# Ordering the scalar engine's split of the first weight unit against its two half-unit loads

A Trainium2 kernel in raw Bass, reviewed for correctness before it was run.

## The reference

~~~python
import math
import jax, jax.numpy as jnp
from jax import lax
import numpy as np
D_MODEL = 1024
BATCH = 1
SEQ = 256
DEPTH = 2
HEAD_DIM = 64
N_HEADS_SB = 8
N_HEADS_MOBA = 8
W_SB = N_HEADS_SB * HEAD_DIM
W_MOBA = N_HEADS_MOBA * HEAD_DIM
N_BRANCH = 2
IN_COLS = 3 * W_SB + 3 * W_MOBA + N_BRANCH * D_MODEL
SB_Q_BLOCK = 128
MOBA_BLOCK = 256
MOBA_TOPK = 3
MOBA_Q_CHUNK = 16
REL_BUCKETS = 32
REL_MAX_DIST = 128
D_FF = 3584
N_EXPERTS = 8
TOP_K = 2
D_FF_EXPERT = 3584
N_DENSE = (DEPTH + 1) // 2
N_MOE = DEPTH // 2
N_MOD = 6
EPS = 1e-6
NEG_INF = -1e30
kernel_name = 'hybrid_stickbreak_moba_moe_block'
def rms_norm(x, g):
    xf = x.astype(jnp.float32)
    y = xf * lax.rsqrt(jnp.mean(xf * xf, axis=-1, keepdims=True) + EPS)
    return (y * g.astype(jnp.float32)).astype(x.dtype)
def rel_bucket(dist):
    max_exact = REL_BUCKETS // 2
    n = jnp.maximum(dist, 0)
    nf = jnp.maximum(n, 1).astype(jnp.float32)
    large = max_exact + (jnp.log(nf / max_exact) / math.log(REL_MAX_DIST / max_exact)
                         * (REL_BUCKETS - max_exact)).astype(jnp.int32)
    large = jnp.minimum(large, REL_BUCKETS - 1)
    return jnp.where(n < max_exact, n, large)
def stick_breaking_attention(q, k, v):
    B, H, S, Dh = q.shape
    nq = S // SB_Q_BLOCK
    scale = Dh ** -0.5
    kpos = jnp.arange(S)
    qb = q.reshape(B, H, nq, SB_Q_BLOCK, Dh).transpose(2, 0, 1, 3, 4)
    def block(args):
        i, qi = args
        qpos = i * SB_Q_BLOCK + jnp.arange(SB_Q_BLOCK)
        z = jnp.einsum('bhqd,bhkd->bhqk', qi, k).astype(jnp.float32) * scale
        mask = kpos[None, :] < qpos[:, None]
        log_1m = jnp.where(mask, -jax.nn.softplus(z), 0.0)
        suffix = lax.cumsum(log_1m, axis=3, reverse=True) - log_1m
        att = jnp.where(mask, jnp.exp(jax.nn.log_sigmoid(z) + suffix), 0.0)
        return jnp.einsum('bhqk,bhkd->bhqd', att.astype(v.dtype), v)
    out = lax.map(block, (jnp.arange(nq), qb))
    return out.transpose(1, 2, 0, 3, 4).reshape(B, H, S, Dh)
def moba_attention(q, k, v, rel_bias):
    B, H, S, Dh = q.shape
    nb = -(-S // MOBA_BLOCK)
    sp = nb * MOBA_BLOCK
    pad = ((0, 0), (0, 0), (0, sp - S), (0, 0))
    kp = jnp.pad(k, pad)
    vp = jnp.pad(v, pad)
    kblk = kp.reshape(B, H, nb, MOBA_BLOCK, Dh)
    vblk = vp.reshape(B, H, nb, MOBA_BLOCK, Dh)
    kmean = jnp.mean(kblk, axis=3)
    n_sel = min(MOBA_TOPK, nb)
    scale = Dh ** -0.5
    nc = S // MOBA_Q_CHUNK
    qc = q.reshape(B, H, nc, MOBA_Q_CHUNK, Dh).transpose(2, 0, 1, 3, 4)
    bidx = jnp.arange(B)[:, None, None, None]
    hidx = jnp.arange(H)[None, :, None, None]
    hidx5 = jnp.arange(H)[None, :, None, None, None]
    blk_off = jnp.arange(MOBA_BLOCK)
    bias_t = rel_bias.T
    def chunk(args):
        i, qi = args
        qpos = i * MOBA_Q_CHUNK + jnp.arange(MOBA_Q_CHUNK)
        own = (i * MOBA_Q_CHUNK) // MOBA_BLOCK
        gate = jnp.einsum('bhqd,bhnd->bhqn', qi, kmean).astype(jnp.float32)
        gate = jnp.where(jnp.arange(nb) < own, gate, NEG_INF)
        _, sel = lax.top_k(gate, n_sel)
        sel_valid = sel < own
        ks = kblk[bidx, hidx, sel]
        vs = vblk[bidx, hidx, sel]
        s_sel = jnp.einsum('bhqd,bhqnkd->bhqnk', qi, ks).astype(jnp.float32) * scale
        spos_sel = sel[..., None] * MOBA_BLOCK + blk_off
        bias_sel = bias_t[hidx5, rel_bucket(qpos[:, None, None] - spos_sel)]
        s_sel = jnp.where(sel_valid[..., None], s_sel + bias_sel.astype(jnp.float32), NEG_INF)
        ko = lax.dynamic_slice_in_dim(kp, own * MOBA_BLOCK, MOBA_BLOCK, axis=2)
        vo = lax.dynamic_slice_in_dim(vp, own * MOBA_BLOCK, MOBA_BLOCK, axis=2)
        s_own = jnp.einsum('bhqd,bhkd->bhqk', qi, ko).astype(jnp.float32) * scale
        dist = qpos[:, None] - (own * MOBA_BLOCK + blk_off)[None, :]
        bias_own = bias_t[:, rel_bucket(dist)]
        s_own = jnp.where(dist >= 0, s_own + bias_own.astype(jnp.float32), NEG_INF)
        logits = jnp.concatenate([s_sel.reshape(B, H, MOBA_Q_CHUNK, n_sel * MOBA_BLOCK), s_own], axis=-1)
        p = jax.nn.softmax(logits, axis=-1).astype(v.dtype)
        p_sel = p[..., :n_sel * MOBA_BLOCK].reshape(B, H, MOBA_Q_CHUNK, n_sel, MOBA_BLOCK)
        p_own = p[..., n_sel * MOBA_BLOCK:]
        return (jnp.einsum('bhqnk,bhqnkd->bhqd', p_sel, vs)
                + jnp.einsum('bhqk,bhkd->bhqd', p_own, vo))
    out = lax.map(chunk, (jnp.arange(nc), qc))
    return out.transpose(1, 2, 0, 3, 4).reshape(B, H, S, Dh)
def hybrid_mixer(h, w_in, w_proj_sb, w_proj_moba, w_out, rel_bias):
    B, S, _ = h.shape
    proj = h @ w_in
    qkv_sb, qkv_moba, gates = jnp.split(proj, [3 * W_SB, 3 * W_SB + 3 * W_MOBA], axis=-1)
    def heads(t, nh):
        return t.reshape(B, S, 3, nh, HEAD_DIM).transpose(2, 0, 3, 1, 4)
    q_a, k_a, v_a = heads(qkv_sb, N_HEADS_SB)
    o_a = stick_breaking_attention(q_a, k_a, v_a)
    o_a = o_a.transpose(0, 2, 1, 3).reshape(B, S, W_SB) @ w_proj_sb
    q_b, k_b, v_b = heads(qkv_moba, N_HEADS_MOBA)
    o_b = moba_attention(q_b, k_b, v_b, rel_bias)
    o_b = o_b.transpose(0, 2, 1, 3).reshape(B, S, W_MOBA) @ w_proj_moba
    g_a, g_b = jnp.split(gates, 2, axis=-1)
    merged = jax.nn.sigmoid(g_a) * o_a + jax.nn.sigmoid(g_b) * o_b
    return merged @ w_out
def swiglu(h, w1, w3, w2):
    return (jax.nn.silu(h @ w1) * (h @ w3)) @ w2
def moe_swiglu(h, w_router, w1, w3, w2):
    logits = (h @ w_router).astype(jnp.float32)
    top_v, top_i = lax.top_k(logits, TOP_K)
    top_w = jax.nn.softmax(top_v, axis=-1)
    combine = jnp.sum(jax.nn.one_hot(top_i, N_EXPERTS, dtype=jnp.float32) * top_w[..., None], axis=-2)
    combine = combine.astype(h.dtype)
    out = jnp.zeros_like(h)
    for e in range(N_EXPERTS):
        out = out + combine[..., e:e + 1] * swiglu(h, w1[e], w3[e], w2[e])
    return out
def modulate_in(x, g_pre, shift, scale):
    return rms_norm(x, g_pre) * (1 + scale[:, None, :]) + shift[:, None, :]
def residual_out(x, y, g_post, gate):
    return x + gate[:, None, :] * rms_norm(y, g_post)
def setup_inputs(seed: int = 0) -> dict:
    key = jax.random.key(seed)
    ks = jax.random.split(key, 20)
    f32 = jnp.float32
    def w(k, shape, fan_in, mult=1.0):
        return jax.random.normal(k, shape, f32) * (mult * fan_in ** -0.5)
    def gain(k, shape):
        return 1.0 + 0.05 * jax.random.normal(k, shape, f32)
    return {
        'x': jax.random.normal(ks[0], (BATCH, SEQ, D_MODEL), f32),
        'c': jax.random.normal(ks[1], (BATCH, D_MODEL), f32),
        'w_mod': w(ks[2], (DEPTH, D_MODEL, N_MOD * D_MODEL), D_MODEL, 0.5),
        'b_mod': 0.01 * jax.random.normal(ks[3], (DEPTH, N_MOD * D_MODEL), f32),
        'g_mix_pre': gain(ks[4], (DEPTH, D_MODEL)),
        'g_mix_post': gain(ks[5], (DEPTH, D_MODEL)),
        'g_ffn_pre': gain(ks[6], (DEPTH, D_MODEL)),
        'g_ffn_post': gain(ks[7], (DEPTH, D_MODEL)),
        'w_in': w(ks[8], (DEPTH, D_MODEL, IN_COLS), D_MODEL),
        'w_proj_sb': w(ks[9], (DEPTH, W_SB, D_MODEL), W_SB),
        'w_proj_moba': w(ks[10], (DEPTH, W_MOBA, D_MODEL), W_MOBA),
        'w_out': w(ks[11], (DEPTH, D_MODEL, D_MODEL), D_MODEL),
        'rel_bias': 0.5 * jax.random.normal(ks[12], (REL_BUCKETS, N_HEADS_MOBA), f32),
        'w1_dense': w(ks[13], (N_DENSE, D_MODEL, D_FF), D_MODEL),
        'w3_dense': w(ks[14], (N_DENSE, D_MODEL, D_FF), D_MODEL),
        'w2_dense': w(ks[15], (N_DENSE, D_FF, D_MODEL), D_FF),
        'w_router': w(ks[16], (N_MOE, D_MODEL, N_EXPERTS), D_MODEL),
        'w1_moe': w(ks[17], (N_MOE, N_EXPERTS, D_MODEL, D_FF_EXPERT), D_MODEL),
        'w3_moe': w(ks[18], (N_MOE, N_EXPERTS, D_MODEL, D_FF_EXPERT), D_MODEL),
        'w2_moe': w(ks[19], (N_MOE, N_EXPERTS, D_FF_EXPERT, D_MODEL), D_FF_EXPERT),
    }
def reference(x, c, w_mod, b_mod, g_mix_pre, g_mix_post, g_ffn_pre, g_ffn_post, w_in, w_proj_sb,
              w_proj_moba, w_out, rel_bias, w1_dense, w3_dense, w2_dense, w_router, w1_moe, w3_moe,
              w2_moe):
    cond = jax.nn.silu(c)
    for l in range(DEPTH):
        mod = cond @ w_mod[l] + b_mod[l]
        sh_mix, sc_mix, gt_mix, sh_ffn, sc_ffn, gt_ffn = jnp.split(mod, N_MOD, axis=-1)
        h = modulate_in(x, g_mix_pre[l], sh_mix, sc_mix)
        y = hybrid_mixer(h, w_in[l], w_proj_sb[l], w_proj_moba[l], w_out[l], rel_bias)
        x = residual_out(x, y, g_mix_post[l], gt_mix)
        h = modulate_in(x, g_ffn_pre[l], sh_ffn, sc_ffn)
        if l % 2 == 0:
            y = swiglu(h, w1_dense[l // 2], w3_dense[l // 2], w2_dense[l // 2])
        else:
            y = moe_swiglu(h, w_router[l // 2], w1_moe[l // 2], w3_moe[l // 2], w2_moe[l // 2])
        x = residual_out(x, y, g_ffn_post[l], gt_ffn)
    return x
_drawn_inputs = setup_inputs
def setup_inputs(seed=0):
    import zlib
    import numpy as np
    out = dict(_drawn_inputs(seed))
    spreads = {}
    factors = {}
    for name, (base, spread) in spreads.items():
        noise = np.random.default_rng([zlib.crc32(name.encode()), seed]).standard_normal(out[name].shape)
        drawn = base * np.exp(spread * noise) if base else spread * noise
        out[name] = __import__('jax').numpy.asarray(drawn.astype(out[name].dtype))
    for name, factor in factors.items():
        out[name] = (out[name] * factor).astype(out[name].dtype)
    return out
~~~

## The kernel before

This version failed with a data race:

~~~text
RaceCondition: Single-core race (core 0)
READ(raw) without proper synchronization with prior op WRITE(raw) that updates raw_full1 to 16, but this READ only waited on raw_full1 >= 0. The prior op is SDMA packets on HWDGE queue of SP (qSPDynamicHW) engines 0,1,2,3,4,5,6,7,8,9,10,11,12,13,14,15 (#6 on engine 0).
Prior Instruction I-58 :  SP DMACopy out=[dt.float32@raw_set+3072:[[12288, 128], [1, 1024]]] in=[dt.float32@in_w_pre_moe_set+1024:[[2048, 128], [1, 1024]]] queue=qSPDynamicHW mode=Copy oob_is_err=True cce_op=AluOpType.bypass single_packet=False ant_dge_precooked=True  update:S[raw_full1]+=16
Current Instruction I-988 : ACT Activation out=[dt.float32r@whi_set+1024:[[6144, 128], [1, 1024]]] in=[dt.float32@raw_set+3072:[[12288, 128], [1, 1024]], 0, 1, 0] func=ActivationFunctionType.Copy  update:S[hi_done]++1
~~~

Parts that the change does not touch are left out, as marked.

~~~python
from contextlib import ExitStack
import concourse.bass as bass
from concourse import mybir
F32 = mybir.dt.float32
F32R = mybir.dt.float32r
I32 = mybir.dt.int32
ALU = mybir.AluOpType
ACT = mybir.ActivationFunctionType
AX = mybir.AxisListType.X
P = 128
D = 1024
KC = D // P
S = 256
C = S // P
DH = 64
HEADS = 8
DEPTH = 2
NB = 512
UNIT = 2048
FF = 3584
FBLK = FF // NB
E = 8
EXTRA = 3
ITEMS = E + EXTRA
BUCKETS = 32
BLK = 10
MIX_UNITS = 28
FFN_UNITS = 6 * FBLK
RAW = 6
SPLIT = 3
LEAD = 2
MODS = 48
FIRST = 8
MOD_UNITS = DEPTH * MODS // 2
EPS = 1e-6
NEG = -1e30
DIST = S + P - 1
# ... lines 38 to 41 left out
FFN_BASE = [0, 2 * FBLK]
WHOLE = (FFN0, MIX1)
# ... lines 44 to 59 left out
MOD_COLUMNS = _mod_columns()
RING = _ring()
RING_POS = {entry: pos for pos, entry in enumerate(RING)}
MODS_AFTER = {s: [] for s in range(MOE0)}
# ... lines 64 to 66 left out
def build(nc, x_d, c_d, mod_units, b_mod, g_rows, pre_units,
          rel_bias, w_router, moe_units, onehot_d, dist_scratch, xn_rows, y_rows, out_d):
    with ExitStack() as ctx:
        def sb(name, shape, dt=F32):
            return ctx.enter_context(nc.sbuf_tensor(name, shape, dt))
        def sem(name):
            return ctx.enter_context(nc.semaphore(name))
# ... lines 74 to 130 left out
        A = sb("A", [P, KC])
# ... lines 132 to 158 left out
        ps = ctx.enter_context(nc.psum_tensor("ps", [P, 8, NB], F32))
# ... lines 160 to 162 left out
        def expert_hidden(b):
# ... lines 164 to 166 left out
            return ohi[:, ks, 0:P], olo[:, ks, 0:P]
        raw_full = [sem(f"raw_full{i}") for i in range(RAW)]
        hi_done = sem("hi_done")
        lo_done = sem("lo_done")
# ... lines 171 to 260 left out
        rexp_in = sem("rexp_in")
        rexp = sem("rexp")
        mem_done = sem("mem_done")
        pos_done = sem("pos_done")
        ctl_done = sem("ctl_done")
        cur_done = sem("cur_done")
        gat_done = sem("gat_done")
        gath_done = sem("gath_done")
        tokid_set = sem("tokid_set")
        rows_out = sem("rows_out")
        rows_in = sem("rows_in")
        idx_ps = sem("idx_ps")
        idx_sb = sem("idx_sb")
        h32e_done = sem("h32e_done")
        ehi_done = sem("ehi_done")
        elo_done = sem("elo_done")
        yg_done = sem("yg_done")
        yrow_done = sem("yrow_done")
        yrow_free = sem("yrow_free")
        pair_done = sem("pair_done")
        spare_set = sem("spare_set")
        first_in = sem("first_in")
        second_in = [sem(f"second_in{c}") for c in range(C)]
        ysum_done = sem("ysum_done")
        zero_set = sem("zero_set")
        zero_out = sem("zero_out")
        gatT_ps = sem("gatT_ps")
        gatT_sb = sem("gatT_sb")
        yhi_done = sem("yhi_done")
        ylo_done = sem("ylo_done")
        comb_ps = sem("comb_ps")
        comb_add = sem("comb_add")
        wcur_done = sem("wcur_done")
        drained = sem("drained")
        def place(s):
            return RING_POS[("unit", s)] if s < MOE0 else s + MOD_UNITS
        def dma_value(s, r):
            return 16 * (place(s) // RAW + 1) + r * 16
        def slot(s):
            return place(s) % RAW
        def number(s, r):
            return s + r * 6
        def splits(s, r=0):
            return number(s, r) - sum(w < s for w in WHOLE)
        def home(s):
            return splits(s) % SPLIT
        def freed(s, r=0):
            return number(s, r) - SPLIT + (0 if any(s - SPLIT <= w < s for w in WHOLE) else 1)
        def wait_at_least(eng, semaphore, value):
            if not isinstance(value, int) or value > 0:
                eng.wait_ge(semaphore, value)
        def split_hi(act, s, r=0, halves=(0, 1)):
            if 0 in halves:
                act.wait_ge(raw_full[slot(s)], dma_value(s, r))
                wait_at_least(act, unit_used, freed(s, r))
            for h in halves:
                part = slice(h * D, (h + 1) * D)
                nc.scalar.activation(whi[:, home(s), part], raw[:, slot(s), part], ACT.Copy).then_inc(hi_done, 1)
        def split_lo(dve, s, r=0, halves=(0, 1)):
            if 0 in halves:
                wait_at_least(dve, unit_used, freed(s, r))
            for h in halves:
                part = slice(h * D, (h + 1) * D)
                dve.wait_ge(hi_done, splits(s, r) * 2 + (h + 1))
                nc.vector.tensor_tensor(wlo[:, home(s), part], raw[:, slot(s), part],
                                        whi[:, home(s), part].bitcast(F32), ALU.subtract).then_inc(lo_done, 1)
        def mod_columns(dve, i):
            pos = RING_POS[("mod", i)]
            dve.wait_ge(raw_full[pos % RAW], 16 * (pos // RAW + 1))
            for n, m in enumerate(MOD_COLUMNS[i]):
                tile = raw[:, pos % RAW, n * D:(n + 1) * D]
                nc.vector.scalar_tensor_tensor(tile, tile, 1.0, condb[:], ALU.mult, ALU.mult,
                                               accum_out=modT[:, m:m + 1]).then_inc(mod_done, 1)
        def stream_lo(dve, s):
            split_lo(dve, s)
            for i in MODS_AFTER[s]:
                mod_columns(dve, i)
        G_PRE = [0, 32, 8, 40]
        G_POST = [16, 48, 24, 56]
        SH = [0, 24, 48, 72]
        SC = [8, 32, 56, 80]
        GT = [16, 40, 64, 88]
        SH_SC_UNITS = [8, 20, 32, 48]
        GT_UNITS = [12, 24, 36, 40]
        GATE_BANK = [0, None, 0, 6]
        AB = [0, 8, 9, 10]
        HI = [0, 8, 12]
        NEXT = [None, FFN0, MIX1, MOE0]
        BLOCK0 = MOE0 - 2
        T_BANK = [None, (6, 4), (6, 4), (6, 0)]
        MERGE_BANK = [(0, 2, 4, 0), (2, 0, 4, 0)]
        Y_BANK = [(2, 4, 3, 5), (4, 5, 0, 1), (2, 4, 3, 5)]
        ORDER = [list(range(BLK)), [2, 6, 0, 1, 3, 4, 5, 7, 8, 9]]
        NEED = [[3, 4, 4, 4, 5, 5, 5, 5], [4, 4, 4, 4, 6, 6, 6, 6]]
        STEP_AT = [16, 19, 22, 25, 28, 31, 33, 36, 38, 41]
        def y_product(eng, q, i):
            if i < (3 if q == 1 else 2):
                eng.wait_ge(yh_done, [0, 2, 5][q] + i + 1)
            else:
                eng.wait_ge(unit_used, NEXT[q + 1] - 3 + i)
        block = ctx.enter_context(nc.Block())
        @block.sync
        def _(sp):
            def load(s, r, src):
                sp.wait_ge(lo_done, splits(s, r) * 2 - (2 * RAW - 2))
                sp.dma_start(raw[:, slot(s), :], src).then_inc(raw_full[slot(s)], 16)
            sp.dma_start(gate[0:1, :], c_d).then_inc(cond_in, 16)
            for c in range(C):
                sp.dma_start(x[:, c, :], x_d[0, c * P:(c + 1) * P, :]).then_inc(x_in[c], 16)
            for pos, (kind, n) in enumerate(RING):
                if pos >= RAW:
                    was, m = RING[pos - RAW]
                    if was == "unit" and m in WHOLE:
                        sp.wait_ge(unit_used, m + 1)
                    elif was == "unit":
                        sp.wait_ge(lo_done, 2 * splits(m) + 2)
                    else:
                        sp.wait_ge(mod_done, 2 * m + 2)
                src = pre_units[n] if kind == "unit" else mod_units[n]
                if pos < 2:
                    sp.dma_start(raw[:, pos, 0:D], src[:, 0:D]).then_inc(unit0_in if pos else mod0_in, 16)
                    sp.dma_start(raw[:, pos, D:UNIT], src[:, D:UNIT]).then_inc(raw_full[pos], 16)
                else:
                    sp.dma_start(raw[:, pos % RAW, :], src).then_inc(raw_full[pos % RAW], 16)
                if pos == 7:
                    sp.wait_ge(dist_sb, 1)
                    sp.dma_start(dist_scratch[:, 0:DIST], distb[:, 0:DIST]).then_inc(dist_out, 16)
                if pos == 24:
                    sp.dma_start(wr[:], w_router[0].rearrange("(k p) e -> p k e", p=P)).then_inc(wr_in, 16)
                if pos == 11:
                    sp.wait_ge(dist_out, 16)
                    sp.dma_start(bias[:], bass.AP(dist_scratch.tensor, 0, [[1, P], [384, HEADS], [1, S]]))\
                        .then_inc(bias_in, 16)
            def load_block(item, e, b):
                for j in range(6):
                    load(BLOCK0 + 6 + j, item * FBLK + b, moe_units[e * FFN_UNITS + b * 6 + (4 + j)])
            def store_rows(p):
                sp.wait_ge(zero_out, 16)
                sp.wait_ge(yrow_done, p * 2 + 2)
                sp.dma_start(y_rows.rearrange("(i p) d -> i p d", p=P)[p], yrow).then_inc(yrow_free, 16)
            def load_later_blocks(item, e, p=None):
                for b in range(2):
                    load_block(item, e, b)
                if p is not None:
                    store_rows(p)
                with sp.Fori(2, FBLK - 1) as b:
                    load_block(item, e, b)
            def load_down(item, prev, first):
                for j in range(2):
                    load(BLOCK0 + first + j, item * FBLK, moe_units[prev * FFN_UNITS + (FFN_UNITS - 2 + j)])
            def load_item(item, e, prev, p):
                for j in range(4):
                    load(BLOCK0 + j, item * FBLK, moe_units[e * FFN_UNITS + j])
                load_down(item, prev, 4)
                load_later_blocks(item, e, p)
            for j in range(4):
                load(MOE0 + j, 0, moe_units[j])
            load_later_blocks(0, 0)
            sp.wait_ge(ctl_done, 1)
            more = sp.value_load(ctli[0:1, 1:2], min_val=E - 1, max_val=ITEMS - 1)
            with sp.Fori(0, more) as p:
                prev = sp.value_load(ctli[0:1, bass.ds(p + 2, 1)], min_val=0, max_val=E - 1)
                e = sp.value_load(ctli[0:1, bass.ds(p + 3, 1)], min_val=0, max_val=E - 1)
                load_item(p + 1, e, prev, p)
            last = sp.value_load(ctli[0:1, bass.ds(more + 2, 1)], min_val=0, max_val=E - 1)
            load_down(more + 1, last, 0)
            sp.wait_ge(x_done, C * 3 + 1)
            sp.dma_start(out_d[0, 0:P, :], x[:, 0, :]).then_inc(x_out, 16)
            for half in range(2):
                cols = slice(half * NB, (half + 1) * NB)
                sp.wait_ge(x_done, C * 3 + half + 2)
                sp.dma_start(out_d[0, P:S, cols], x[:, 1, cols]).then_inc(x_out, 16)
            sp.wait_ge(x_out, 48)
        @block.scalar
        def _(act):
            def first_norm():
                act.wait_ge(sq1_done, 2)
                act.wait_ge(sq_done, 1)
                act.wait_ge(sqx1_done, 1)
                def x_transposed(i):
                    c, half = divmod(i, 2)
                    act.wait_ge(xT_done, i + 1)
                    nc.scalar.activation(h32[:, 4 * half:4 * half + 4, c * P:(c + 1) * P],
                                         bank[2 * half + c].rearrange("p (k t) -> p k t", k=4), ACT.Copy).then_inc(xT_sb, 1)
                def first_hidden(k):
                    act.wait_ge(ab_done, k + 1)
                    nc.scalar.activation(hhi[:, k, :], h32[:, k, :], ACT.Identity, scale=A[:, k:k + 1],
                                         bias=modT[:, k:k + 1]).then_inc(hhi_done, 1)
                def quarter(n, done):
                    part = slice(n * NB, (n + 1) * NB)
                    nc.scalar.activation(whi[:, home(0), part], raw[:, slot(0), part], ACT.Copy).then_inc(done, 1)
                for i in range(2):
                    x_transposed(i)
                act.wait_ge(unit0_in, 16)
                quarter(0, quarter_hi)
                x_transposed(2)
                act.wait_ge(xT_sb, 3)
                first_hidden(0)
                quarter(1, hi_done)
                x_transposed(3)
                split_hi(act, 0, halves=(1,))
                act.wait_ge(xT_sb, 4)
                for k in range(1, KC):
                    split_hi(act, k)
                    first_hidden(k)
                    if k > 1:
                        act.wait_ge(hlo_done, k - 1)
                    nc.scalar.activation(eb[:, k % 2, 0:S], h32[:, k, :], ACT.Identity, scale=A[:, k:k + 1],
                                         bias=modT[:, k:k + 1]).then_inc(eb_done, 1)
            def square_y(q, i):
                c, half = divmod(i, 2)
                cols = slice(half * NB, (half + 1) * NB)
                if q == 1:
                    act.wait_ge(yadd_done, 4 * (FBLK - 1) + i + 1)
                else:
                    y_product(act, q, i)
                if i == 0:
                    act.wait_ge(rstd_done, C * (q + 1))
                    act.wait_ge(at_done, 16 * (q // 2 + 1))
                if 4 * q + i:
                    act.wait_ge(ysq_done, 4 * q + i)
                scr = eb[:].rearrange("p a n -> p (a n)")[:, 0:NB]
                nc.scalar.activation(scr, yacc[:, c, cols] if q == 1 else bank[Y_BANK[q][i]], ACT.Square,
                                     scale=1.0 / 32, accum_out=ss[:, i:i + 1]).then_inc(ysq_done, 1)
            def square_x(n, c):
                act.wait_ge(x_done, C * (n - 1) + c + 1)
                act.wait_ge(sq_done, C * (n - 1) + c + 1)
                scr = at2[:].rearrange("p a b n -> p (a b n)")[:, 0:D]
                nc.scalar.activation(scr, x[:, c, :], ACT.Square, scale=1.0 / 32, accum_out=ss[:, 4 + c:5 + c])\
                    .then_inc(sq_done, 1)
            def hidden_a(n, c):
                act.wait_ge(xT_done, 4 * n + 2 * c + 1)
                if n == 3:
                    nc.scalar.activation(h32[:, 0:4, c * P:(c + 1) * P],
                                         bank[T_BANK[n][c]].rearrange("p (k t) -> p k t", k=4), ACT.Copy).then_inc(h32a, 4)
                    return
                if c == 0:
                    act.wait_ge(ab_done, AB[n] + 1)
                for k in range(4):
                    nc.scalar.activation(h32[:, k, c * P:(c + 1) * P], bank[T_BANK[n][c]][:, k * P:(k + 1) * P],
                                         ACT.Identity, scale=A[:, k:k + 1],
                                         bias=modT[:, SH[n] + k:SH[n] + k + 1]).then_inc(h32a, 1)
            def hidden_hi(n, c, half):
                cs = slice(c * P, (c + 1) * P)
                act.wait_ge(h32b if half else h32a, KC * (n - 1) + 4 * (c + 1))
                ks = slice(4 * half, 4 * half + 4)
                nc.scalar.activation(hhi[:, ks, cs], h32[:, ks, cs], ACT.Copy).then_inc(hhi_done, 1)
            def router_transition():
                square_y(2, 0)
                square_y(2, 1)
                split_hi(act, MOE0)
                square_x(3, 0)
                square_y(2, 2)
                hidden_a(3, 0)
                square_y(2, 3)
                act.wait_ge(xh_done, 1)
                act.wait_ge(sq_done, C * 3)
                nc.scalar.activation(at2[:].rearrange("p a b n -> p (a b n)")[:, 0:NB], x[:, 1, 0:NB], ACT.Square,
                                     scale=1.0 / 32, accum_out=ss[:, 5:6]).then_inc(sq_done, 1)
                for half in range(2):
                    act.wait_ge(xT_done, 4 * 3 + 2 + half + 1)
                    nc.scalar.activation(h32[:, 4 * half:4 * half + 4, P:S],
                                         bank[T_BANK[3][1] + half].rearrange("p (k t) -> p k t", k=4), ACT.Copy)\
                        .then_inc(h32b if half else h32a, 4)
                act.wait_ge(rstd_done, C * 4)
                nc.scalar.activation(xn[:, 1, :], x[:, 1, :], ACT.Copy, scale=rstd[:, 1:2]).then_inc(xn_done, 1)
                for c in range(C):
                    act.wait_ge(xn_done, C * 3 + c + 1)
                    act.dma_start(xn_rows[c * P:(c + 1) * P, :], xn[:, c, :]).then_inc(rows_out, 16)
            def transition(q):
                n = q + 1
                s0 = NEXT[n] + 1
                square_y(q, 0)
                square_y(q, 1)
                split_hi(act, s0, halves=(0,))
                square_x(n, 0)
                split_hi(act, s0, halves=(1,))
                split_hi(act, s0 + 1, halves=(0,))
                if q != 1:
                    square_y(q, 2)
                hidden_a(n, 0)
                hidden_hi(n, 0, 0)
                hidden_hi(n, 0, 1)
                if q == 1:
                    square_y(q, 2)
                square_y(q, 3)
                split_hi(act, s0 + 1, halves=(1,))
                split_hi(act, s0 + 2)
                square_x(n, 1)
                hidden_a(n, 1)
                hidden_hi(n, 1, 0)
                hidden_hi(n, 1, 1)
            def mixer(l):
                base = MIX1 if l else MIX0
                def block_out(i):
                    j = ORDER[l][i]
                    if l == 0 and i < 3:
                        act.wait_ge(first_ps, i + 1)
                    else:
                        act.wait_ge(unit_used, base + (8 if l == 0 and i == 3 else 2 * i + 2))
                    if j == 3 and l == 0:
                        act.wait_ge(dist_out, 16)
                    if l:
                        first = 2 * ((i + 1) % 2)
                    else:
                        first = 2 * i if i < 4 else 2 * (i % 2)
                    src = ps[:, first:first + 2, :]
                    if j in (0, 1, 3, 4):
                        b = [0, 1, None, 2, 3][j]
                        nc.scalar.activation(qk[:, b * D:(b + 1) * D].rearrange("p (i n) -> p i n", i=2), src, ACT.Copy,
                                             scale=DH ** -0.5 if b % 2 == 0 else 1.0).then_inc(blk_evac, 1)
                    elif j in (2, 5):
                        nc.scalar.activation(vals[:, j // 4, :, :], src, ACT.Copy).then_inc(blk_evac, 1)
                    else:
                        nc.scalar.activation(gates[:, :, (j - 6) * NB:(j - 5) * NB], src, ACT.Copy)\
                            .then_inc(blk_evac, 1)
                def after_scores(p):
                    z = ps[:, 4 + 2 * (p % 2):6 + 2 * (p % 2), 0:384]
                    if p < 4:
                        pair = 4 * l + p
                        act.wait_ge(z_done, 16 * l + 2 * p + 2)
                        nc.scalar.activation(eb[:], z, ACT.Abs).then_inc(z_abs, 1)
                        act.wait_ge(z_abs, pair + 1)
                        nc.scalar.activation(eb[:], eb[:], ACT.Exp, scale=-1.0).then_inc(sb_exp1, 1)
                        act.wait_ge(sb_exp1, pair + 1)
                        nc.scalar.activation(eb[:], eb[:], ACT.Ln, bias=1.0).then_inc(sb_ln, 1)
                        return
                    for s in range(2):
                        nmo = 8 * l + 2 * (p - 4) + s
                        act.wait_ge(mo_max, 2 * (nmo + 1))
                        nc.scalar.activation(eb[:, s, 0:S], eb[:, s, 0:S], ACT.Exp, bias=nmx[:, 2 * s:2 * s + 1],
                                             accum_out=rs[:, 2 * s:2 * s + 1]).then_inc(mo_exp, 1)
                        nc.scalar.activation(eb[:, s, S:384], eb[:, s, S:384], ACT.Exp,
                                             bias=nmx[:, 2 * s + 1:2 * s + 2],
                                             accum_out=rs[:, 2 * s + 1:2 * s + 2]).then_inc(mo_exp, 1)
                def after_arg(p):
                    for s in range(2):
                        n = 16 * l + 2 * p + s
                        z = bank[4 + 2 * (p % 2) + s][:, 0:384]
                        act.wait_ge(arg_done, n + 1)
                        if p < 4:
                            nc.scalar.activation(at2[:, p % 2, s, :], z, ACT.Exp).then_inc(sb_att, 1)
                        else:
                            nc.scalar.activation(at2[:, p % 2, s, :], z, ACT.Copy).then_inc(at_done, 1)
                def after_pv(p):
                    act.wait_ge(pv_done, 8 * l + p + 1)
                    nc.scalar.activation(ohi[:, p, :], bank[4 + 2 * (p % 2)][:, 0:S], ACT.Copy).then_inc(ohi_done, 1)
                def attention(pos):
                    if pos + 1 in STEP_AT[2:]:
                        after_pv(STEP_AT.index(pos + 1) - 2)
                    if pos not in STEP_AT:
                        return
                    a = STEP_AT.index(pos)
                    if 1 <= a < 9:
                        after_arg(a - 1)
                    if a < 8:
                        after_scores(a)
                def sigmoid(i):
                    half, branch = divmod(i, 2)
                    act.wait_ge(blk_evac, BLK * (l + 1))
                    cols = slice(branch * D + half * NB, branch * D + (half + 1) * NB)
                    nc.scalar.activation(gates[:, :, cols], gates[:, :, cols], ACT.Sigmoid).then_inc(sig_done, 1)
                def merged_hi(half):
                    for c in range(C):
                        act.wait_ge(mT_done, 4 * l + 2 * half + c + 1)
                        nc.scalar.activation(hhi[:, 4 * half:4 * half + 4, c * P:(c + 1) * P],
                                             bank[6 + c][:].rearrange("p (k t) -> p k t", k=4),
                                             ACT.Copy).then_inc(mhi_done, 1)
                for u in range(MIX_UNITS - 2):
                    if u == 4:
                        nc.scalar.preload_act_table_set("natural_log_exp_and_others")
                    if u == 25:
                        merged_hi(1)
                    if u > 1 if l else u >= FIRST - LEAD:
                        split_hi(act, base + u + LEAD)
                    attention(2 * u)
                    if l == 0 and u == 7:
                        for i in range(4):
                            block_out(i)
                    elif u < 20 and u % 2 == 1 and (l or u > 8):
                        block_out(u // 2)
                    attention(2 * u + 1)
                    if 19 <= u < 23:
                        sigmoid(u - 19)
                    if u == 22:
                        nc.scalar.preload_act_table_set("exp_and_others" if l else "silu_and_others")
                    if u == 23:
                        merged_hi(0)
            def last_squares():
                act.wait_ge(rstd_done, C * 4)
                for c in range(C):
                    act.wait_ge(comb_add, 2 * c + 2)
                    act.wait_ge(ysq_done, 12 + c)
                    nc.scalar.activation(gdiag, first_rows[:, c, :], ACT.Square, scale=1.0 / 32, accum_out=ss[:, c:c + 1])\
                        .then_inc(ysq_done, 1)
            def ffn_silu(n, t, units):
                for c in range(n):
                    act.wait_ge(unit_used, units)
                    wait_at_least(act, g_done, t * n + base_of[n])
                    nc.scalar.activation(silu[:, c, :], bank[c][:], ACT.Silu).then_inc(silu_done, 1)
            def ffn_ghi(n, t, c, out):
# ... lines 662 to 786 left out
        def _(dve):
# ... lines 788 to 795 left out
            def first_norm():
                dve.wait_ge(cond_done, 2)
                for n, landed in enumerate((mod0_in, raw_full[0])):
                    dve.wait_ge(landed, 16)
                    m = MOD_COLUMNS[0][n]
# ... lines 801 to 806 left out
                for k in range(KC):
# ... lines 808 to 814 left out
                    def quarter(n, ready, done):
                        part = slice(n * NB, (n + 1) * NB)
                        dve.wait_ge(ready, 1)
                        nc.vector.tensor_tensor(wlo[:, home(0), part], raw[:, slot(0), part],
                                                whi[:, home(0), part].bitcast(F32), ALU.subtract).then_inc(done, 1)
                    if k:
# ... lines 821 to 1491 left out
        def _(pe):
# ... lines 1493 to 1534 left out
            def whole_half(n, c, out):
                s0 = NEXT[n]
                if c == 0:
                    pe.wait_ge(raw_full[slot(s0)], dma_value(s0, 0))
                for k in range(4):
                    pe.wait_ge(h32a, KC * (n - 1) + 4 * c + k + 1)
                    ins = nc.tensor.matmul(out, h32[:, k, c * P:(c + 1) * P], raw[:, slot(s0), k * NB:(k + 1) * NB],
                                           start=k == 0, stop=False)
                return ins
# ... lines 1544 to 2074 left out
def kernel(**inputs):
# ... lines 2076 to 2082 left out
    args = [nc.dram_tensor(k, a.shape, mybir.dt.from_np(a.dtype), kind="ExternalInput").ap()
            for k, a in arrays.items()]
    scratch = nc.dram_tensor("dist_scratch", (HEADS, 384), F32, kind="Internal").ap()
    out = nc.dram_tensor("out_0", (1, S, D), F32, kind="ExternalOutput").ap()
    rows = nc.dram_tensor("xn_rows", (S, D), F32, kind="Internal").ap()
    sums = nc.dram_tensor("y_rows", (ITEMS * P, D), F32, kind="Internal").ap()
# ... lines 2089 to 2092 left out
~~~

## The change

The first weight unit arrives in two half-loads with separate semaphores, so that the scalar engine can round its first two 512-column quarters before the rest has landed. The change makes the scalar engine wait for the unit's second load on `raw_full[slot(0)]` before it rounds columns 1024 to 2047 into `whi`. The value comes from `dma_value(0, 0)`, the same formula that every later unit uses. The early start on the first two quarters is kept.

~~~diff
--- before.py
+++ after.py
@@ -457,8 +457,9 @@
                 act.wait_ge(xT_sb, 3)
                 first_hidden(0)
                 quarter(1, hi_done)
                 x_transposed(3)
+                act.wait_ge(raw_full[slot(0)], dma_value(0, 0))
                 split_hi(act, 0, halves=(1,))
                 act.wait_ge(xT_sb, 4)
                 for k in range(1, KC):
                     split_hi(act, k)
~~~

## The check

The check is the build for the chip, then a run in the instruction-level simulator with its race detector on. The run must end, and the outputs must be finite and agree with the reference within bounds. The ways it can end:

A. it passes
B. a data race: two accesses to the same memory (SBUF, PSUM or DRAM) that nothing orders, a PSUM bank conflict among them
C. a semaphore race: a wait that different increments can meet, or an increment or clear that is not ordered with a wait and can change what the wait sees
D. deadlock or hang: instructions wait on each other for ever, whether the build finds the cycle, the simulator stops, or the run times out
E. NaN or inf turns up in an output or on the way
F. wrong values: finite, but they differ from the reference by more than the check allows
G. a read of memory that was never written or still holds another tile's data, or an access out of bounds
H. the build refuses the kernel: no space, an operand or instruction that the hardware rules do not allow, or a check of the builder such as low-precision accumulation
I. the chip stops the program with an error

## The review, before the run

**The reported pair.** The earlier failure names the SP load into `raw_set+3072` and an ACT Copy into `whi_set+1024`. With 2048 columns per slot, 3072 is slot 1, columns 1024 to 2047. That is the second statement for `pos < 2`: `sp.dma_start(raw[:, pos, D:UNIT], src[:, D:UNIT]).then_inc(raw_full[pos], 16)`. The report fixes `place(0)` at 1.

The reader is `split_hi(act, 0, halves=(1,))`. It skips its own wait, because that wait stands under `if 0 in halves`. The two `quarter` calls that replace half 0 wait only on `unit0_in`.

**The new wait.** `slot(0)` is 1 % 6 = 1, and `dma_value(0, 0)` is 16 * (1 // 6 + 1) + 0 = 16. The first half-load of this unit increments `unit0_in`, not `raw_full[1]`, so 16 can only mean that columns D:UNIT have fully landed. The wait precedes the Copy on the same queue. The reported pair is ordered.

**Can the value be met by another increment?** The next user of `raw_full[1]` is ring position 7, which raises it to 32. SP reaches that load only after `sp.wait_ge(lo_done, 2 * splits(m) + 2)`, which is 2 for unit 0. The second `lo_done` needs `hi_done` 2, so it needs the Copy behind the new wait. The two increments cannot overlap.

**Deadlock.** Positions 0 to 5 are issued with no ring wait, since `if pos >= RAW` is false for them. Before them SP issues only the loads of `c_d` and `x`, also without a wait. The DMA that ACT now waits for depends on no ACT work, so no cycle is added.

**First two quarters.** They read columns 0:512 and 512:1024, both inside 0:D, after `act.wait_ge(unit0_in, 16)`. This is safe.

**Vector side.** `split_lo` for half 1 waits for `hi_done` at 2: one increment from `quarter(1, hi_done)` and one from the half-1 Copy. It reads `raw` and `whi` behind that. The DMA is now ordered before it through ACT, the same chain that later units use. The first mod unit waits for `mod0_in` and `raw_full[0]` for its two halves.

**whi reuse.** `freed(0)` is -2, so the omitted `unit_used` wait for unit 0 would have been empty. Unit 3 is the first to share home 0, and its full `split_hi` waits for `unit_used` 1.

**Other buffers in `first_norm`.** `first_hidden(0)` reads `h32` chunk 0, written by transposes 0 and 2, after `act.wait_ge(xT_sb, 3)`. The later chunks follow `act.wait_ge(xT_sb, 4)`. Writing `eb[:, k % 2]` at k = 3 reuses the buffer of k = 1 after `hlo_done` 2, which fits one increment per chunk starting at k = 0. The DVE code that would confirm this is not shown.

**Counts, shapes, numerics.** The edit adds no increment and no arithmetic. The `hi_done` and `lo_done` totals, dtypes, indices and layouts are as before. The Copy now reads the complete weights.

**Least trust.** The PE consumption of unit 0 and the rest of DVE's `first_norm` are left out. They must pair `quarter_hi` with the separate semaphore for the first low part. The previous run stopped at this race, so a second fault later in the program could have been hidden. No visible line points to one: the only load and read pair that had lost its wait is the one repaired here.

Chances: A 83%, B 7%, C 2%, D 3%, E 1%, F 2%, G 1%, H 0.5%, I 0.5%.

Forecast: A

## The result

The version passed the check. It also gave the right result on a Trainium2 chip.

## Why

The failed run and the passed run differ by one line, so that line decides the case. The old report named the pair: SP's load into `raw_set+3072` and ACT's Copy into `whi_set+1024`, with the remark that the read "only waited on raw_full1 >= 0". One slot of `raw` holds 2048 columns, so 3072 is slot 1, columns 1024 to 2047. The source `in_w_pre_moe_set+1024` is the second half of weight unit 0.

**Why the wait was missing.** `split_hi` waits for its DMA under `if 0 in halves`. Every full call passes there, and a call with `(1,)` alone normally follows one with `(0,)`, as in `transition`. In `first_norm` the two `quarter` calls replace half 0, and ACT waits for `unit0_in` before them. That semaphore covers only `src[:, 0:D]`. The call `split_hi(act, 0, halves=(1,))` therefore had no wait on the load of columns D to UNIT.

**Why the new line is enough.** `place(0)` is 1, so `slot(0)` is 1 and `dma_value(0, 0)` is 16. At position 1 SP issues `sp.dma_start(raw[:, pos, D:UNIT], src[:, D:UNIT]).then_inc(raw_full[pos], 16)`. This is the first increment of `raw_full[1]`; the first half goes to `unit0_in`. The wait stands ahead of the Copy in ACT's own stream, so the Copy starts only when all 16 have arrived. The Trainium skill's page "DMA: Bandwidth & Descriptors" states that only the full 16 means the data has landed, and that two transfers in flight on one semaphore can fill a count between them. The separate semaphores for the two halves avoid that.

**Why no later load can meet the wait early.** Position 7 is the next load into slot 1. SP issues it behind `sp.wait_ge(lo_done, 2 * splits(m) + 2)`, which is 2 for unit 0. `split_lo` waits for `hi_done` at 2 for half 1, and that second count comes from the Copy behind the new wait.

**Why it does not hang.** The load waited for is at position 1, and `if pos >= RAW` keeps the ring waits away from positions 0 to 5. SP's earlier transfers, of `c_d` and `x`, are issued without a wait.

**The vector side.** The subtraction for the second half reads the same columns of `raw`. It follows the Copy through `hi_done`, so the ACT wait orders this read as well.

**Slips that would have broken it (not run).**
- A wait on `raw_full[0]` would cover the second half of the first mod unit, and the race on slot 1 would remain.
- A wait on `unit0_in` again would add nothing, since ACT has already passed it.
- The new line placed after the Copy would come too late for the read it must protect.
- A value of 32 would make ACT wait for the load at position 7. In SP's order that load stands behind the `lo_done` wait, which needs the Copy that ACT has not yet issued, so neither engine would move.

**What is not settled.** No chip run of the old version is shown, so whether its race would have shown as wrong numbers is unknown. The calls by which DVE takes up unit 0, and PE's use of it, are in omitted lines; the pass vouches for them, but their code cannot be followed here.

## On a chip

A simulator pass leaves open whether the chip's own DMA timing and activation-table rounding still give results within the bounds; here the run on a Trainium2 chip gave the right result. That the tables are not exact to fp32 rests on the Trainium skill's page "ScalarE: Activation LUTs"; how closely the simulator follows them rests on nothing shown.

## The review in hindsight

The forecast was right. The step that decided it was reading the offsets of the old report as slot 1, columns 1024 to 2047, and then working out `slot(0)` and `dma_value(0, 0)`: "so 16 can only mean that columns D:UNIT have fully landed". It also closed two of the ways in which an added wait can go wrong. It showed that the next increment of `raw_full[1]` lies behind `lo_done`, and that the awaited load depends on no ACT work.

One step was stated more firmly than the printed code allows. The claim that the second `lo_done` "needs the Copy behind the new wait" takes DVE's handling of unit 0 from `split_lo` as printed, while the call for that unit is in omitted lines. The passed check agrees with the step. The warning that a second fault could hide behind the first was fair, and none appeared.

## What to carry to other kernels

When a load is split into parts with their own semaphores, list for each reader the columns it touches and the semaphore that covers them. A helper that waits only on its first part loses that wait when a caller replaces the first part with other code, so check every partial call. For an added wait, compute the slot and value with numbers, then check that no later increment can meet it early and that the awaited transfer needs nothing, directly or through another engine, that the waiting engine issues only after the wait.
